# A change to a kernel

A Trainium2 kernel in raw Bass. Each change is traced through the code before it is run; then its result is given, and at the end why.

## The inputs

From the reference program:

~~~python
D_MODEL = 1024
BATCH = 1
SEQ = 256
DEPTH = 2
HEAD_DIM = 64
N_HEADS = D_MODEL // HEAD_DIM
SB_HEADS = N_HEADS // 4
DIL_HEADS = N_HEADS - SB_HEADS
DIL_PATTERNS = ((128, 1), (512, 4), (2048, 16))
DIL_GROUP_HEADS = DIL_HEADS // len(DIL_PATTERNS)
OUT_WIDTH = (SB_HEADS + DIL_GROUP_HEADS) * HEAD_DIM
BLOCK = 128
N_BUCKETS = 32
MAX_DISTANCE = 2048
D_FF = 2816
RWKV_HEAD = 64
RWKV_HEADS = D_MODEL // RWKV_HEAD
D_DECAY_LORA = 64
D_AAA_LORA = 64
D_GATE_LORA = 160
NORM_EPS = 1e-6
GN_EPS = 64e-5
NEG_INF = -1e30
N_EVEN = (DEPTH + 1) // 2
N_ODD = DEPTH // 2
D_PLE = 256
D_POOL = 512
D_CONV = D_MODEL - D_POOL
POOL_WINDOWS = (2, 4, 8, 16)
N_POOL_GROUPS = len(POOL_WINDOWS)
POOL_GROUP_DIM = D_POOL // N_POOL_GROUPS
CONV_WIDTH = 31
D_IN_PROJ = D_POOL + 2 * D_CONV
D_FF_DENSE = 2816
N_EXPERTS = 8
TOP_K = 2
D_FF_EXPERT = 3584
N_DENSE = (DEPTH + 1) // 2
N_MOE = DEPTH // 2
DEEPNORM_ALPHA = (2.0 * DEPTH) ** 0.25
DEEPNORM_BETA = (8.0 * DEPTH) ** -0.25
def setup_inputs(seed=0):
    out = dict(first_inputs(seed))
    for name, value in second_inputs(seed + 1).items():
        if name != "x":
            out[name + "_2"] = value
    return out
def setup_inputs(seed=0):
    import zlib
    import numpy as np
    out = dict(_drawn_inputs(seed))
    spreads = {}
    factors = {'attn_q_norm': 7.901,
     'attn_k_norm': 7.716,
     'rw_w1': 8.0,
     'rw_w2': 8.0,
     'rw_a2': 2.903,
     'rw_kk': 80.579,
     'rw_lnx_b': 8.0,
     'pool_scale_2': 23.347,
     'conv_b_2': 6.582,
     'conv_ln_g_2': 27.573,
     'conv_ln_b_2': 29.994}
    for name, (base, spread) in spreads.items():
        noise = np.random.default_rng([zlib.crc32(name.encode()), seed]).standard_normal(out[name].shape)
        drawn = base * np.exp(spread * noise) if base else spread * noise
        out[name] = __import__('jax').numpy.asarray(drawn.astype(out[name].dtype))
    for name, factor in factors.items():
        out[name] = (out[name] * factor).astype(out[name].dtype)
    return out
~~~

## The kernel

This version passes the check below. Parts that the changes do not touch are left out, as marked.

~~~python
from contextlib import ExitStack
import numpy as np
import concourse.bass as bass
from concourse import mybir
F32 = mybir.dt.float32
F32R = mybir.dt.float32r
ALU = mybir.AluOpType
ACT = mybir.ActivationFunctionType
AX_X = mybir.AxisListType.X
P = 128
D = 1024
T = 256
KT = D // P
TT = T // P
D_FF = 2816
D_FF_EXPERT = 3584
N_EXPERTS = 8
CHUNK = 256
# ... lines 19 to 42 left out
HALVES = 4
# ... lines 44 to 86 left out
    before = (row < col).astype(np.float32)
# ... lines 88 to 115 left out
def stream_order():
    order = []
    def several(name, first, n, split=True):
        order.extend((name, i, split) for i in range(first, first + n))
    def ffn(gate, up, down, first, n, before_last=None):
        for i in range(n + 1):
            if i < n:
                order.extend([(gate, first + i, True), (up, first + i, True)])
            if i == n and before_last is not None:
# ... lines 125 to 128 left out
    ffn("ffn_w_gate", "ffn_w_up", "ffn_w_down", 0, n_ffn)
    several("attn_w_in", 0, 12)
    several("attn_w_out", 0, 2)
    ffn("ffn_w_gate", "ffn_w_up", "ffn_w_down", n_ffn, n_ffn)
    ffn("ffn_w_gate", "ffn_w_up", "ffn_w_down", 2 * n_ffn, n_ffn)
# ... lines 134 to 140 left out
    ffn("ffn_w_gate", "ffn_w_up", "ffn_w_down", 3 * n_ffn, n_ffn)
    for layer in range(2):
# ... lines 143 to 148 left out
        if layer == 0:
            ffn("dense_w1_2", "dense_w3_2", "dense_w2_2", 0, n_ffn, ("ple_w_2", 0, True))
# ... lines 151 to 187 left out
class Kernel:
    def __init__(self, nc, ctx, dram, out):
# ... lines 190 to 203 left out
        self.w_hi, self.w_hi_scratch = sb_rounded("weights_hi", HALVES * HALF)
        self.w_lo, self.w_lo_scratch = sb_rounded("weights_lo", HALVES * HALF)
        source, scratch = sb_rounded("source", 2 * KT * T)
        self.source = source[:, 0:KT * T], source[:, KT * T:2 * KT * T]
# ... lines 208 to 243 left out
        self.src_hi, self.src = track("source_hi_ready"), track("source_ready")
# ... lines 245 to 247 left out
        self.ffn, self.all = FfnTracks(track, "ffn"), FfnTracks(track, "all")
# ... lines 249 to 273 left out
        self.half = {(*stream[n][:2], s): j for j, (n, s) in enumerate(self.halves)}
# ... lines 275 to 280 left out
        first = min(n for n, (name, _, _) in enumerate(self.stream) if name.startswith("exp_"))
        self.first_wide = first
        turn = [RAW_SLOTS + i for i in range(MORE_SLOTS)] + [(first - len(AFTER_MIXES) + i) % RAW_SLOTS for i in range(RAW_SLOTS)]
        self.slot, self.landing, self.before = [], [], []
# ... lines 285 to 314 left out
    def weights(self, j):
        at = slice((j % HALVES) * HALF, (j % HALVES + 1) * HALF)
        return self.w_hi[:, at], self.w_lo[:, at]
    def taken(self, name, i, part=1):
        return self.w_read, self.half[name, i, part] + 1
# ... lines 320 to 324 left out
def ahead(k, name, i, part, done, most=HALVES):
    n = k.unit[name, i]
    if part is None:
        before = [j for j, (m, _) in enumerate(k.halves) if m < n]
        upto = len(before) + HALVES
    else:
        upto = k.half[name, i, part] + most
# ... lines 332 to 334 left out
def split_hi(k, name, i, part=None, most=HALVES):
    for j in ahead(k, name, i, part, k.hi_done, most):
# ... lines 337 to 340 left out
        if j >= HALVES:
            k.act.wait_ge(k.w_read, j - HALVES + 1)
        k.act.copy(k.weights(j)[0], raw_half(k, j)).then_inc(k.w_hi_ready, 1)
        k.hi_done = j + 1
def split_lo(k, name, i, part=None, most=HALVES):
    for j in ahead(k, name, i, part, k.lo_done, most):
        hi, lo = k.weights(j)
        k.dve.wait_ge(k.w_hi_ready, j + 1)
        k.dve.tensor_tensor(lo, raw_half(k, j), hi.bitcast(F32), ALU.subtract).then_inc(k.w_ready, 1)
        k.lo_done = j + 1
def split_both(split, k, name, i):
    split(k, name, i, 0)
    split(k, name, i, 1)
def mm(k, dst, lhsT, rhs, start, stop, shared=False):
    return k.pe.matmul(dst, lhsT, rhs, start=start, stop=stop, skip_group_check=shared)
def mm3(k, dst, w, at, src, src_at, start, stop, shared, moving_weights=False):
    for i, (a, b) in enumerate(((0, 0), (0, 1), (1, 0))):
        lhsT, rhs = (src[b][:, src_at], w[a][:, at]) if moving_weights else (w[a][:, at], src[b][:, src_at])
        ins = mm(k, dst, lhsT, rhs, start and i == 0, stop and i == 2, shared)
    return ins
def source_hi(k, fill, i, piece, width=T, src_hi=None):
    src_hi = src_hi or k.src_hi
    k.act.copy(blk(k.source[0], i, width), piece).then_inc(*src_hi.step((fill, i)))
def source_lo(k, fill, i, piece, width=T, src_hi=None, src=None):
    src_hi, src = src_hi or k.src_hi, src or k.src
    k.dve.wait_ge(*src_hi.at((fill, i)))
    k.dve.tensor_tensor(blk(k.source[1], i, width), piece, blk(k.source[0], i, width).bitcast(F32),
                        ALU.subtract).then_inc(*src.step((fill, i)))
# ... lines 369 to 379 left out
def root_scalar(k, f, bank, n, eps):
    k.act.wait_ge(*k.norm_sums.at((f, "square")))
    k.act.activation(k.std[:, :], k.bank[bank][:, 0:T], ACT.Sqrt, bias=k.con(eps),
                     scale=1.0 / n).then_inc(*k.norm_roots.step((f, "std")))
# ... lines 384 to 438 left out
def token_norm_vector(k, f, z, centred, ready, by_halves=False):
# ... lines 440 to 447 left out
    def scale(q):
# ... lines 449 to 459 left out
    if by_halves:
# ... lines 461 to 464 left out
        scale(0)
        scale(2)
        spread(0)
        spread(1)
        scale(1)
        scale(3)
# ... lines 471 to 476 left out
    scale(0)
    stats(3)
    moments(1)
    scale(2)
    spread(1)
    scale(1)
    scale(3)
def token_norm_scalar(k, f, tt):
    n = TokenNorm(k)
    k.act.wait_ge(*k.normed.at((f, "moments", tt)))
    k.act.activation(n.std[tt], n.var[tt], ACT.Sqrt, bias=k.con("eps_ln"), scale=1.0)\
# ... lines 488 to 502 left out
def token_turned_scalar(k, f, banks, bias, high, step):
    for kt in range(KT):
        k.act.wait_ge(*k.norm_sums.at((f, "turned", kt // 2)))
        k.act.activation(high(kt), turned(k, banks, kt), ACT.Identity, bias=k.col(bias, f[1] * KT + kt),
                         scale=1.0).then_inc(*step(kt))
def turned_low_vector(k, fill, f, banks, bias, high, low, kt):
    k.dve.wait_ge(*k.src_hi.at((fill, kt | 1)))
    k.dve.scalar_tensor_tensor(low(kt), turned(k, banks, kt), k.col(bias, f[1] * KT + kt), high(kt).bitcast(F32),
                               ALU.add, ALU.subtract).then_inc(*k.src.step((fill, kt)))
def norm_to_x_vector(k, f, centred, order=(0, 1, 2, 3)):
    n = TokenNorm(k)
    _, bias = norm_rows(k, f)
    for q in order:
        tt, c = divmod(q, 2)
        k.dve.wait_ge(*k.normed.at((f, "centred", q)))
        k.dve.scalar_tensor_tensor(quarter(k.x, q), quarter(centred, q), n.rstd[tt], quarter(bias, c), ALU.mult, ALU.add)\
            .then_inc(*k.x_normed.step((f, q)))
def add_x_tensor(k, start):
    for q in range(4):
        mm(k, k.bank[q][:, :], k.con("alpha_ident"), quarter(k.x, q), start, False, True)
def split_x_scalar(k, fill, x_ready, f, src_hi=None):
# ... lines 524 to 531 stand in the diff
        ready(kt)
        mm(k, bank[:, :], w[0][:, at], k.source_pairs[:, 2 * kt * T:2 * (kt + 1) * T], kt == 0, False, True)
    k.pe.wait_ge(k.w_ready, j + 1)
    for kt, at in tiles:
        ins = mm(k, bank[:, 0:T], w[1][:, at], ffn_source(k, 0, kt), False, kt == KT - 1, True)
    return ins
def unit_banks(k, i):
    return [[k.bank[(4 if i else 0) + 2 * b + part] for part in range(2)] for b in range(2)]
def ffn_tensor(k, f, tr, names, first, n, late=False):
    gate_name, up_name, down_name = names
    for i in range(n):
        banks = unit_banks(k, i)
        for part, name in ((0, gate_name), (1, up_name)):
            for s in range(2):
                j = k.half[name, first + i, s]
                k.pe.wait_ge(k.w_hi_ready, j + 1)
                for b in range(2):
# ... lines 549 to 554 left out
                    ins = both_parts(k, banks[b][part], k.weights(j), j, tiles,
                                     lambda kt: k.pe.wait_ge(*k.src.at((f, kt))) if awaited else None)
# ... lines 557 to 563 left out
        if i > 0 and late:
            down_tensor(k, f, tr, down_name, first, i - 1, n)
        elif i > 0:
            down_tokens_tensor(k, f, tr, down_name, first, i - 1, n, True)
    if late:
        down_tensor(k, f, tr, down_name, first, n - 1, n)
    else:
        k.pe.wait_ge(*tr.hidden.at((f, n - 1, 1, "bank")))
        per_layer_input_tensor(k, 0)
        last_down_tokens_tensor(k, f, tr, down_name, first + n - 1, n - 1)
def down_tokens_tensor(k, f, tr, name, first, i, n, with_x=False):
    for b in range(2):
        j = k.half[name, first + i, b]
# ... lines 577 to 589 left out
def last_down_tokens_tensor(k, f, tr, name, u, i, taken=2):
    halves = [k.half[name, u, b] for b in range(2)]
    k.pe.wait_ge(k.w_ready, halves[1] + 1)
    k.pe.wait_ge(*tr.hidden.at((f, i, 1, "lo")))
    for q in range(4):
# ... lines 595 to 599 left out
        if q < 3 or not taken:
            ins.then_inc(*tr.down.step((f, q)))
    if taken:
        ins.then_inc(k.w_read, taken)
def down_tensor(k, f, tr, name, first, i, n):
    for b in range(2):
        j = k.half[name, first + i, b]
# ... lines 607 to 617 left out
def ffn_scalar(k, f, tr, names, first, n, late=False):
    gate_name, up_name, down_name = names
# ... lines 620 to 627 left out
    for i in range(n):
        first_late = late and i == 0
        split_both(split_hi, k, gate_name, first + i)
        split_hi(k, up_name, first + i, 0)
        k.act.wait_ge(*k.taken(gate_name, first + i))
# ... lines 633 to 637 left out
        for b in range(2):
            k.act.wait_ge(*(tr.products.at((f, i)) if b == 0 else k.taken(up_name, first + i)))
# ... lines 640 to 643 left out
        for b in range(2):
            j = 2 * (i % 2) + b
            k.act.wait_ge(*tr.hidden.at((f, i, b, "product")))
            if i >= 2:
                k.act.wait_ge(*k.taken(down_name, first + i - 2))
            k.act.copy(blk(k.hidden[0], j), blk(k.act_buf, j)).then_inc(*tr.gates.step((f, i, b, "hi")))
        if i > 0:
            split_both(split_hi, k, down_name, first + i - 1)
    if late:
        split_both(split_hi, k, down_name, first + n - 1)
    else:
        split_hi(k, "ple_w_2", 0, 0)
        split_hi(k, down_name, first + n - 1, 0)
def ffn_vector(k, f, tr, names, first, n, late=False):
    gate_name, up_name, down_name = names
# ... lines 659 to 667 left out
    for i in range(n):
        split_both(split_lo, k, gate_name, first + i)
        split_lo(k, up_name, first + i, 0)
# ... lines 671 to 675 left out
        split_lo(k, up_name, first + i, 1)
# ... lines 677 to 686 left out
            j = 2 * (i % 2) + b
            piece = blk(k.act_buf, j)
            k.dve.wait_ge(*tr.gates.at((f, i, b, "silu")))
            k.dve.wait_ge(*tr.hidden.at((f, i, b, "up" if late else "bank")))
            k.dve.tensor_tensor(piece, piece, blk(k.xn, j), ALU.mult).then_inc(*tr.hidden.step((f, i, b, "product")))
        for b in range(2):
            j = 2 * (i % 2) + b
            k.dve.wait_ge(*tr.gates.at((f, i, b, "hi")))
            k.dve.tensor_tensor(blk(k.hidden[1], j), blk(k.act_buf, j), blk(k.hidden[0], j).bitcast(F32), ALU.subtract)\
                .then_inc(*tr.hidden.step((f, i, b, "lo")))
# ... lines 697 to 714 stand in the diff
DENSE_NAMES = ("dense_w1_2", "dense_w3_2", "dense_w2_2")
EXPERT_IN, EXPERT_DOWN = "exp_in_2", "exp_w2_2"
FFN_UNITS = D_FF // CHUNK
EXPERT_UNITS = D_FF_EXPERT // CHUNK
def half_ffn_tensor(k, which):
    ffn_tensor(k, f"half{which}", k.ffn, FFN_NAMES, which * FFN_UNITS, FFN_UNITS, True)
def half_ffn_scalar(k, which, before):
    f = f"half{which}"
    for i in range(KT):
        if before is not None:
# ... lines 725 to 728 left out
        elif i == 2:
            split_hi(k, "ffn_w_gate", 0, 0, 1)
        elif i == KT // 2:
            k.act.wait_ge(k.x_landed[1], 16)
        k.act.activation(ffn_source(k, 0, i), blk(k.x, i), ACT.Copy,
                         scale=k.col("ffn_norm", which * KT + i)).then_inc(*k.src_hi.step((f, i)))
    if which == 0:
        for most in (2, 3):
            split_hi(k, "ffn_w_gate", 0, 0, most)
    squares_scalar(k, f, k.x, KT, lambda i: None)
# ... lines 739 to 747 stand in the diff
        k.dve.scalar_tensor_tensor(ffn_source(k, 1, i), blk(k.x, i), k.col("ffn_norm", which * KT + i),
# ... lines 749 to 755 stand in the diff
    n = KT // 2
    k.pool.wait_ge(*k.norm_roots.at((f, "square", KT - 1)))
    while n > 0:
        k.pool.tensor_tensor(k.sq[:, 0:n * T], k.sq[:, 0:n * T], k.sq[:, n * T:2 * n * T], ALU.add)\
            .then_inc(*k.square_sum.step((f, n)))
        k.pool.wait_ge(*k.square_sum.at((f, n)))
        n //= 2
def project_tensor(k, name, i, bank, fill=None, tokens_first=False, between=None, blocks=1):
    for s in range(2):
        jh = k.half[name, i, s]
        k.pe.wait_ge(k.w_ready, jh + 1)
        for j in range(2):
            for k4 in range(KT // 2):
                kt = s * KT // 2 + k4
                if fill is not None and j == 0:
                    k.pe.wait_ge(*k.src.at((fill, kt // blocks)))
# ... lines 772 to 778 left out
        if s == 0 and between is not None:
# ... lines 780 to 862 left out
def attention_out_tensor(k, u, s, blocks):
    j = k.half["attn_w_out", u, s]
    k.pe.wait_ge(k.w_ready, j + 1)
    k.pe.wait_ge(*k.src.at(("merged", MERGED_AT + 2 * u + s)))
    at = slice((MERGED_AT + 2 * u + s) * T, (MERGED_AT + 2 * u + s + 1) * T)
    for c in blocks:
# ... lines 869 to 872 left out
    if KT - 1 in blocks:
# ... lines 874 to 945 left out
def attention_scalar(k):
    a = AttentionTiles(k)
    for i in range(KT):
        k.act.wait_ge(*k.x_added.at(("half0", i)))
        k.act.activation(blk(k.source[0], i), blk(k.x, i), ACT.Copy, scale=k.col("mix_norm", i))\
            .then_inc(*k.src_hi.step(("attn", i)))
    squares_scalar(k, "attn", k.x, KT, lambda i: None)
    k.act.mul(a.minus, k.con("ident"), -1.0).then_inc(*k.at_act.step("minus"))
    for i in range(12):
        split_hi(k, "attn_w_in", i, 0)
        if i == 3:
            for h in range(SB_HEADS):
                soft = a.slot[h][:, 0:N_LOGIT]
                k.act.wait_ge(*k.at_act.at(("exp", h)))
                k.act.activation(soft, soft, ACT.Ln, bias=k.con("one"), scale=1.0).then_inc(*k.at_act.step(("ln", h)))
# ... lines 961 to 963 left out
        if i == 1:
            root_scalar(k, "attn", SUMS_BANK, D, "eps_rms")
            k.act.activation(a.std_of_token, k.bank[SUMS_BANK][:, T:T + TT], ACT.Sqrt, bias=k.con("eps_rms"), scale=1.0 / D)\
                .then_inc(*k.norm_roots.step(("attn", "std_of_token")))
        bank = k.bank[unit_bank(i)]
        if i in BY_TOKENS:
            k.act.wait_ge(*k.taken("attn_w_in", i))
# ... lines 971 to 973 left out
            for tt in range(TT):
                ins = k.act.activation(a.V[:, tt * D + block * T:tt * D + (block + 1) * T], bank[:, tt * T:(tt + 1) * T],
                                       ACT.Copy, scale=a.rstd_of_token[:, tt:tt + 1])
            ins.then_inc(*k.at_act.step(("unit", i)))
        elif i >= 2:
            k.act.wait_ge(*k.taken("attn_w_in", i))
# ... lines 980 to 983 left out
        if i == 2:
# ... lines 985 to 988 left out
            for h in range(SB_HEADS):
                soft = a.slot[h][:, 0:N_LOGIT]
                k.act.wait_ge(*k.at_act.at(("abs", h)))
                k.act.activation(soft, soft, ACT.Exp, scale=-1.0).then_inc(*k.at_act.step(("exp", h)))
# ... lines 993 to 997 left out
        for u in NORM_AFTER.get(i, ()):
# ... lines 999 to 1001 left out
            k.act.activation(a.norm_tiles(u)[0], k.bank[6 + u % 2][:, :], ACT.Sqrt, scale=1.0 / HEAD)\
# ... lines 1003 to 1025 left out
    for u in range(2):
        split_both(split_hi, k, "attn_w_out", u)
def dilated_exp_scalar(k, a, j):
    for tt in (1, 0):
        width, w4 = N_GROUPS * P * (tt + 1), a.task(j, tt)
        small = w4[:, 2 * N_GROUPS * T:2 * N_GROUPS * T + 4]
        k.act.wait_ge(*k.at_dve.at(("least", j, tt)))
        k.act.activation(w4[:, 0:width], w4[:, 0:width], ACT.Exp, bias=small[:, 1:2], scale=1.0,
                         accum_out=small[:, 2:3]).then_inc(*k.at_act.step(("exp", j, tt)))
def dilated_turn_scalar(k, a, j):
    for tt in (1, 0):
        n, pt = N_GROUPS * (tt + 1), a.task(j, tt)[:, N_GROUPS * T:2 * N_GROUPS * T]
        for p0 in range(0, n, 4):
            m = min(4, n - p0)
            k.act.wait_ge(*k.at_mm.at(("turned", j, tt, p0 // 4)))
            k.act.copy(pt[:, p0 * P:(p0 + m) * P], task_banks(k, j, tt)[p0 // 4][:, 0:m * P])\
                .then_inc(*k.at_act.step(("turned", j, tt, p0 // 4)))
# ... lines 1043 to 1048 stand in the diff
            .then_inc(*k.src.step(("attn", i)))
    for i in range(12):
        split_lo(k, "attn_w_in", i, 0)
        if i == 3:
            k.dve.wait_ge(k.tables_landed, 48)
            for h in range(SB_HEADS):
                soft, plus, between = (a.slot[h][:, n * N_LOGIT:(n + 1) * N_LOGIT] for n in range(3))
                k.dve.wait_ge(*k.at_act.at(("ln", h)))
                k.dve.scalar_tensor_tensor(plus, k.bank[h][:, 0:N_LOGIT], 0.0, soft, ALU.max, ALU.add)\
                    .then_inc(*k.at_dve.step(("plus", h)))
            for h in range(SB_HEADS):
# ... lines 1060 to 1071 left out
        split_lo(k, "attn_w_in", i, 1)
# ... lines 1073 to 1090 left out
                                       ALU.mult).then_inc(*k.at_dve.step(("normed", u)))
    dilated_share_vector(k, a, 0)
    dilated_logits_vector(k, a, 1)
    for i in range(2):
        source_lo(k, "merged", MERGED_AT + i, blk(a.merged, i))
    dilated_share_vector(k, a, 1)
    dilated_logits_vector(k, a, 2)
    dilated_share_vector(k, a, 2)
    dilated_logits_vector(k, a, 3)
    source_lo(k, "merged", MERGED_AT + 2, blk(a.merged, 2))
    dilated_share_vector(k, a, 3)
# ... lines 1102 to 1110 stand in the diff
        k.dve.scalar_tensor_tensor(blk(k.x, c), k.bank[OUT_BANKS[c // 2]][:, (c % 2) * T:(c % 2 + 1) * T], 1.0, blk(k.x, c),
                                   ALU.mult, ALU.add).then_inc(*k.x_added.step(("attn", c)))
def dilated_logits_vector(k, a, j):
    for tt in (1, 0):
        n_keys = P * (tt + 1)
        width, per_bank = N_GROUPS * n_keys, min(N_GROUPS, 512 // n_keys)
        w4 = a.task(j, tt)
        small = w4[:, 2 * N_GROUPS * T:2 * N_GROUPS * T + 4]
        off = (j * N_GROUPS * N_LOGIT) + (0 if tt == 0 else N_GROUPS * P)
        k.dve.wait_ge(*k.at_mm.at(("logits", j, tt)))
# ... lines 1121 to 1211 left out
def rwkv_project_tensor(k, t, use, name, u, which):
# ... lines 1213 to 1215 left out
    for j in range(2):
        for kt in range(KT):
            if j == 0 and u == 0:
                k.pe.wait_ge(*k.rw_dve.at((which, kt)))
            ins = mm(k, bank[:, j * T:(j + 1) * T], w[:, kt * CHUNK + j * P:kt * CHUNK + (j + 1) * P],
                     blk(t.xm[which], kt), kt == 0, kt == KT - 1)
# ... lines 1222 to 1263 left out
def wo_tensor(k, t, u, blocks):
    w = k.raw_unit("rw_wo", u)
    if 0 in blocks:
        k.pe.wait_ge(*k.landed(k.unit["rw_wo", u]))
        claim_bank(k, ("wo", u))
    for kt in blocks:
# ... lines 1270 to 1300 left out
def rwkv_tensor(k):
# ... lines 1302 to 1306 left out
    for i, which in enumerate((MIX_W, MIX_A)):
        for kt in range(KT):
            k.pe.wait_ge(*k.rw_dve.at((which, kt)))
            ins = mm(k, use_bank(k, ("lora", i))[0:HEAD, 0:T], w_in[:, (i * KT + kt) * HEAD:(i * KT + kt + 1) * HEAD],
                     blk(t.xm[which], kt), kt == 0, kt == KT - 1)
# ... lines 1312 to 1343 left out
    for blocks in (range(KT - 2 * PAIRS, KT - PAIRS), range(KT - PAIRS, KT)):
        for v in range(4):
            for _ in wo_tensor(k, t, v, blocks):
# ... lines 1347 to 1370 left out
def rwkv_scalar(k):
# ... lines 1372 to 1380 left out
    for i, (dst, offset) in enumerate(((t.ld, "rw_w0"), (t.a, "rw_a0"))):
        for c in range(0, KT, 2):
            n = 4 * i + c // 2
            k.act.wait_ge(*(k.raw_taken.at(("lora_out", 0)) if n == 7 else k.rw_mm.at(("out", n))))
            for j in range(2):
                ins = k.act.activation(blk(dst, c + j), use_bank(k, ("out", n))[:, j * T:(j + 1) * T], ACT.Sigmoid,
                                       bias=k.col(offset, c + j), scale=1.0)
# ... lines 1388 to 1393 left out
    for u in range(UNITS):
        k.act.wait_ge(*ve.at(("before", u)))
        k.act.activation(unit_of(t.grow, u), unit_of(t.cum, u), ACT.Exp, scale=DECAY_SCALE)
        k.act.activation(unit_of(t.ld, u), unit_of(t.ld, u), ACT.Exp, scale=DECAY_SCALE)
        k.act.activation(unit_of(t.cum, u), unit_of(t.cum, u), ACT.Exp, scale=-DECAY_SCALE)\
# ... lines 1399 to 1482 left out
def rwkv_vector(k):
# ... lines 1484 to 1492 left out
    def mixed(which):
        for kt in range(KT):
            dve.scalar_tensor_tensor(blk(t.xm[which], kt), blk(t.xx, kt), k.col("rw_mix", which * KT + kt),
                                     blk(k.xn, kt), ALU.mult, ALU.add).then_inc(*k.rw_dve.step((which, kt)))
# ... lines 1497 to 1528 left out
    split_lo(k, "rw_wo", 3)
# ... lines 1530 to 1548 left out
N_MAT = 2 * TT
C = RW_CHUNK
QUADRANTS = ((0, 0), (1, 1), (0, 1), (1, 0))
def half_columns(z, size, which):
    return z.rearrange("p (q w b) -> p q w b", w=2, b=size)[:, :, which, :]
# ... lines 1554 to 1559 left out
        first, second = t.homes[slot]
# ... lines 1561 to 1571 left out
        self.S = [t.states[:, (slot * 4 + i) * HEAD:(slot * 4 + i + 1) * HEAD] for i in range(4)]
# ... lines 1573 to 1585 left out
def pair_tensor(k, t, kt, slot):
# ... lines 1587 to 1593 left out
    for s in range(TT):
        for i, src in enumerate((z.bt, z.kt_)):
            for h, c in QUADRANTS:
                at = (2 * s + i) * P
                mm(k, z.b[h][part(c), at:at + P].rearrange("p (w t) -> p w t", w=2), src[part(h), chunk_columns(s, c)],
# ... lines 1599 to 1613 left out
    for li, size in enumerate(LEVELS):
# ... lines 1615 to 1629 left out
        elif 1 < li < 4:
            dst, src = (("BH", z.bt), ("KH", z.kt_))[li - 2]
            pe.wait_ge(*g.at((kt, dst)))
            for s in range(TT):
                ins = pe.transpose(b1[:, s * P:(s + 1) * P], src[:, s * P:(s + 1) * P], ident)
# ... lines 1635 to 1696 left out
def pair_scalar(k, t, kt, slot):
# ... lines 1698 to 1732 left out
    act.activation(z.y2, b0[:, 0:T], ACT.Sqrt, bias=k.con("eps_gn"), scale=1.0 / HEAD).then_inc(*a.step((kt, "std")))
    yield
def pair_vector(k, t, kt, slot):
# ... lines 1736 to 1741 left out
    for h in range(2):
        half = 2 * N_MAT * C
        dve.wait_ge(*p.at((kt, "sc", 1, 1, h, 1 - h)))
        dve.tensor_tensor(z.sc_cols[:, h * half:(h + 1) * half].rearrange("p (m x) -> p m x", m=N_MAT),
# ... lines 1746 to 1758 left out
    for li, size in enumerate(LEVELS):
        last = li == len(LEVELS) - 1
        if earlier is not None:
# ... lines 1762 to 1821 left out
def pair_gpsimd(k, t, kt, slot):
# ... lines 1823 to 1826 left out
    def hat(src, name):
        src3 = src.rearrange("p (c t) -> p c t", t=C)
# ... lines 1829 to 1885 left out
def mixer_tensor(k, layer):
    t = MixerTiles(k)
    f = ("conv", layer)
    for q, u in enumerate(IN_ORDER):
        if q >= 4:
            k.pe.wait_ge(*k.mix_act.at((layer, "in", q - 4)))
        project_tensor(k, "w_in_2", 6 * layer + u, 4 + q % 4, ("mix", layer) if q == 0 else None, blocks=1 + layer)
# ... lines 1893 to 1919 left out
    for half in range(2):
        j = k.half["conv_pw_2", layer, half]
        k.pe.wait_ge(k.w_ready, j + 1)
        for c in range(4):
            for k2 in range(2):
                kt = 2 * half + k2
                if c == 0:
                    k.pe.wait_ge(*k.src.at((f, kt)))
# ... lines 1928 to 1933 left out
    halves = [k.half["w_out_2", 4 * layer + 3, s] for s in range(2)]
# ... lines 1935 to 1944 left out
def mixer_out_tensor(k, layer, v, s, fill):
    j, kt = k.half["w_out_2", 4 * layer + v, s], 2 * v + s
    k.pe.wait_ge(k.w_ready, j + 1)
    k.pe.wait_ge(*k.src.at((fill, 3 if v < 2 else 1)))
# ... lines 1949 to 1954 left out
def mixer_scalar(k, layer):
# ... lines 1956 to 1959 left out
    if layer == 0:
        split_x_scalar(k, ("mix", 0), k.x_added, "half3")
        norm_rows_load(k, ("ln2", 0))
    norm_rows_load(k, ("ln1", layer))
    for q, u in enumerate(IN_ORDER):
        split_both(split_hi, k, "w_in_2", 6 * layer + u)
        bank, two = k.bank[4 + q % 4], slice(2 * (u % 2) * T, 2 * (u % 2) * T + 2 * T)
        k.act.wait_ge(*k.taken("w_in_2", 6 * layer + u))
# ... lines 1968 to 1976 left out
    for g in range(4):
        k.act.wait_ge(*(k.mix_mm.at((layer, "pool", g)) if g < 3 else k.raw_taken.at(("pool_w_2", layer))))
        k.act.activation(blk(k.source[0], g), k.bank[g][:, 0:T], ACT.Copy, scale=k.col("pool_scale_2", layer * 4 + g))\
            .then_inc(*k.src_hi.step((("pool", layer), g)))
# ... lines 1981 to 1988 left out
    for g in range(4):
        k.act.wait_ge(*k.mix_dve.at((layer, "scaled", g)))
        k.act.activation(blk(t.y, g), blk(t.y, g), ACT.Silu, bias=k.col("conv_ln_b_2", layer * 4 + g), scale=1.0)\
            .then_inc(*k.mix_act.step((layer, "silu", g)))
        k.act.wait_ge(*k.mix_act.at((layer, "silu", g)))
        k.act.copy(blk(k.source[0], 4 + g), blk(t.y, g)).then_inc(*k.src_hi.step((f, g)))
    split_hi(k, "w_out_2", 4 * layer + 1, 1)
    split_both(split_hi, k, "conv_pw_2", layer)
    k.act.wait_ge(*k.taken("conv_pw_2", layer))
    for u in range(2):
        k.act.copy(blk(k.source[0], 2 + u, 2 * T), k.bank[6 + u][:, :]).then_inc(*k.src_hi.step((("point", layer), u)))
    split_both(split_hi, k, "w_out_2", 4 * layer + 2)
    k.act.wait_ge(k.p_landed, 16 * (layer + 1))
    k.act.copy(k.p_parts[0], p_tile(k)).then_inc(*k.src_hi.step(("p", layer)))
# ... lines 2003 to 2008 left out
    if layer == 0:
        token_turned_scalar(k, f, LN1_BANKS, "ln1_b_2", lambda i: ffn_source(k, 0, i), lambda i: k.src_hi.step(("dense", i)))
# ... lines 2011 to 2022 left out
                    k.dve.wait_ge(*k.mix_dve.at((layer, "v", g)))
                    ins = k.dve.tensor_scalar(y, tap, w, k.col("conv_b_2", layer * 4 + g), ALU.mult, ALU.add)
                else:
                    k.dve.wait_ge(*k.mix_dve.at((layer, "tap", g, j - 1)))
                    ins = k.dve.scalar_tensor_tensor(y, tap, w, y, ALU.mult, ALU.add)
                ins.then_inc(*k.mix_dve.step((layer, "tap", g, j)))
                yield
def some(steps, n):
    for _ in range(n):
        next(steps, None)
# ... lines 2033 to 2039 stand in the diff
        split_lo(k, "w_in_2", 6 * layer + u, 0)
        some(taps, 8 if q > 3 else 0)
        split_lo(k, "w_in_2", 6 * layer + u, 1)
        some(taps, 8 if q == 4 else 0)
        if u >= 4:
            k.dve.wait_ge(*k.mix_act.at((layer, "in", q)))
            for g in (2 * (u - 4), 2 * (u - 4) + 1):
                k.dve.tensor_tensor(t.vp[:, g, PAD_CONV:VP], blk(t.val, g), blk(t.gate, g), ALU.mult)\
                    .then_inc(*k.mix_dve.step((layer, "v", g)))
    some(taps, 2 * (CONV_WIDTH - TE_TAPS) - 24)
    split_lo(k, "pool_w_2", layer)
    for g in range(4):
        k.dve.wait_ge(*k.src_hi.at((("pool", layer), g)))
        k.dve.scalar_tensor_tensor(blk(k.source[1], g), k.bank[g][:, 0:T], k.col("pool_scale_2", layer * 4 + g),
                                   blk(k.source[0], g).bitcast(F32), ALU.mult, ALU.subtract)\
            .then_inc(*k.src.step((("pool", layer), g)))
    some(taps, 2 * (CONV_WIDTH - TE_TAPS))
    split_lo(k, "w_out_2", 4 * layer, 0)
# ... lines 2058 to 2065 left out
    split_lo(k, "w_out_2", 4 * layer, 1)
# ... lines 2067 to 2070 left out
    split_lo(k, "w_out_2", 4 * layer + 1, 0)
    for g in range(4):
        k.dve.wait_ge(*k.src_hi.at((f, g)))
        k.dve.tensor_tensor(blk(k.source[1], 4 + g), blk(t.y, g), blk(k.source[0], 4 + g).bitcast(F32), ALU.subtract)\
            .then_inc(*k.src.step((f, g)))
    split_lo(k, "w_out_2", 4 * layer + 1, 1)
    split_both(split_lo, k, "conv_pw_2", layer)
    for u in range(2):
        source_lo_wide(k, ("point", layer), u, 2 + u, k.bank[6 + u][:, :])
    split_both(split_lo, k, "w_out_2", 4 * layer + 2)
    k.dve.wait_ge(*k.src_hi.at(("p", layer)))
    k.dve.tensor_tensor(k.p_parts[1], p_tile(k), k.p_parts[0].bitcast(F32), ALU.subtract).then_inc(*k.src.step(("p", layer)))
    split_lo(k, "w_out_2", 4 * layer + 3, 0)
    f = ("ln1", layer)
    token_norm_vector(k, f, lambda q: k.bank[q][:, :], t.z,
                      lambda q: k.dve.wait_ge(*(k.mix_mm.at((layer, "out", q)) if q < 3 else k.taken("w_out_2", 4 * layer + 3))))
# ... lines 2087 to 2091 left out
def source_lo_wide(k, fill, i, at, piece):
    k.dve.wait_ge(*k.src_hi.at((fill, i)))
    k.dve.tensor_tensor(blk(k.source[1], at, 2 * T), piece, blk(k.source[0], at, 2 * T).bitcast(F32), ALU.subtract)\
        .then_inc(*k.src.step((fill, i)))
def mixer_gpsimd(k, layer):
    t = MixerTiles(k)
    if layer == 0:
        k.pool.wait_ge(*k.x_added.at(("rwkv", KT - 1)))
        k.pool.wait_ge(k.w_ready, k.half["ffn_w_up", 3 * FFN_UNITS, 1] + 1)
# ... lines 2101 to 2131 left out
def per_layer_input_tensor(k, layer, taken=1):
    for s in range(2):
        j = k.half["ple_w_2", layer, s]
        k.pe.wait_ge(k.w_ready, j + 1)
        k.pe.wait_ge(*k.src.at(("p", layer)))
# ... lines 2137 to 2141 left out
        if taken == 1 or s == 1:
            ins.then_inc(k.w_read, taken)
def gate_products_tensor(k, layer, u, s, tt):
    c, j, ins = u // 2, k.half["ple_gate_w_2", 4 * layer + u, s], None
# ... lines 2146 to 2151 left out
def per_layer_tensor(k, layer):
    f = ("ln2", layer)
    token_norm_tensor(k, f, (dense_z, moe_z)[layer](k), gate_turn_banks(layer))
    for u in range(3):
        for s in range(2):
            k.pe.wait_ge(k.w_ready, k.half["ple_gate_w_2", 4 * layer + u, s] + 1)
            if u < 2:
                k.pe.wait_ge(*k.src.at((f, 3 if u == 0 else 5 + 2 * s)))
# ... lines 2160 to 2162 left out
    k.pe.wait_ge(k.w_ready, k.half["ple_gate_w_2", 4 * layer + 3, 1] + 1)
# ... lines 2164 to 2183 left out
def per_layer_scalar(k, layer):
# ... lines 2185 to 2189 left out
    token_turned_scalar(k, f, banks, "ln2_b_2", lambda i: blk(k.source[0], i), lambda i: k.src_hi.step((f, i)))
    for u in range(4):
        if u < 3:
            split_both(split_hi, k, "ple_gate_w_2", 4 * layer + u)
        else:
            split_hi(k, "ple_gate_w_2", 4 * layer + u, 0)
        if u % 2:
            for tt in range(TT):
                q = 2 * tt + u // 2
                k.act.wait_ge(*(k.ple_mm.at(layer) if u == 3 and tt == 0 else k.taken("ple_gate_w_2", 4 * layer + u)))
                k.act.activation(quarter(gate, q), k.bank[GATE_BANKS[layer][q]][:, :], ACT.Sigmoid)\
                    .then_inc(*k.ple_act.step((layer, q)))
    if layer == 0:
        for pair in range(KT // 2):
            k.act.wait_ge(*k.mix_mm.at(("x", pair)))
            k.act.copy(blk(k.source[0], pair, 2 * T), k.bank[banks[pair]][:, :]).then_inc(*k.src_hi.step((("mix", 1), pair)))
def per_layer_vector(k, layer):
    gate, prod = per_layer_tiles(k)
    f, z, banks = ("ln2", layer), (dense_z, moe_z)[layer](k), gate_turn_banks(layer)
    if layer == 0:
        u = FFN_UNITS - 1
        token_norm_vector(k, f, lambda q: k.bank[q][:, :], z,
                          lambda q: k.dve.wait_ge(*tokens_done(k, "dense", k.ffn, DENSE_NAMES[2], u, q)))
    else:
        token_norm_vector(k, f, lambda q: quarter(z, q), z, lambda q: None, True)
    for kt in range(KT):
        turned_low_vector(k, f, f, banks, "ln2_b_2", lambda i: blk(k.source[0], i), lambda i: blk(k.source[1], i), kt)
        if kt == 3:
            split_lo(k, "ple_gate_w_2", 4 * layer, 0, 2)
    norm_to_x_vector(k, f, z, (0, 2, 1, 3))
    for u in range(4):
        if u < 3:
            split_both(split_lo, k, "ple_gate_w_2", 4 * layer + u)
        else:
            split_lo(k, "ple_gate_w_2", 4 * layer + u, 0)
# ... lines 2225 to 2234 left out
    if layer == 0:
        for pair in range(KT // 2):
            source_lo_wide(k, ("mix", 1), pair, pair, k.bank[banks[pair]][:, :])
# ... lines 2238 to 2242 left out
        self.logits, self.order, self.first, self.second = (small[:, i * TT * E:(i + 1) * TT * E] for i in range(4))
# ... lines 2244 to 2274 left out
    first, second = t.chosen[:, 0:E], t.chosen[:, E:2 * E]
# ... lines 2276 to 2306 left out
        chained(k.dve.tensor_reduce(i1, eq, AX_X, ALU.min), ("first", n))
# ... lines 2308 to 2340 left out
    before = k.hi_done, k.lo_done
# ... lines 2342 to 2352 left out
    after = k.hi_done, k.lo_done
# ... lines 2354 to 2357 left out
def all_products_tensor(k, i):
    tr = k.all
    banks = [k.bank[4 + 2 * (i % 2)], k.bank[5 + 2 * (i % 2)]]
    for q in range(4):
        j = k.half[EXPERT_IN, 2 * i + q // 2, q % 2]
# ... lines 2363 to 2399 left out
def all_scalar(k):
# ... lines 2401 to 2408 left out
    for i in range(KT):
        source_hi(k, "all", i, blk(k.sq, i), src_hi=k.all_src_hi)
    n = E * EXPERT_UNITS
    tr = k.all
    for i in range(n):
        for u in (2 * i, 2 * i + 1):
            split_both(split_hi, k, EXPERT_IN, u)
        for b in range(2):
            j = 2 * (i % 2) + b
            piece = blk(k.act_buf, j)
            k.act.wait_ge(*(tr.products.at(("all", i)) if b == 0 else k.taken(EXPERT_IN, 2 * i + 1)))
# ... lines 2420 to 2423 left out
            if i >= 2:
                k.act.wait_ge(*k.taken(EXPERT_DOWN, i - 2))
            k.act.copy(blk(k.hidden[0], j), piece).then_inc(*tr.gates.step(("all", i, b, "hi")))
        if i > 0:
            split_both(split_hi, k, EXPERT_DOWN, i - 1)
    last_splits(k, split_hi, 2)
    last_splits(k, split_hi)
def all_vector(k):
    t = MoeTiles(k)
    k.dve.wait_ge(*k.own_dve.at(("gathered", 0, 3)))
    for i in range(KT):
        source_lo(k, "all", i, blk(k.sq, i), src_hi=k.all_src_hi, src=k.all_src)
    k.dve.wait_ge(*k.spread_act.at(E - 2))
    n = E * EXPERT_UNITS
    tr = k.all
    for i in range(n):
        for u in (2 * i, 2 * i + 1):
            split_both(split_lo, k, EXPERT_IN, u)
# ... lines 2442 to 2452 left out
        if i > 0:
            split_both(split_lo, k, EXPERT_DOWN, i - 1)
    last_splits(k, split_lo, 2)
# ... lines 2456 to 2462 left out
    last_splits(k, split_lo)
# ... lines 2464 to 2518 left out
def own_gather_scalar(k, t, p, spare):
    mt, sc = k.own_mm, k.own_act
    if p >= 2:
        k.act.wait_ge(*k.taken(EXPERT_IN, 2 * (2 * p - 2) * EXPERT_UNITS - 1))
# ... lines 2523 to 2545 left out
def own_gather_vector(k, t, p):
    if p >= 2:
        k.dve.wait_ge(*k.taken(EXPERT_IN, 2 * (2 * p - 2) * EXPERT_UNITS - 1))
# ... lines 2549 to 2552 left out
def own_tensor(k):
# ... lines 2554 to 2558 left out
    def products(n, part):
        e, i = divmod(n, EXPERT_UNITS)
        bank = k.bank[4 + n % 2]
        for s in range(2):
            j = k.half[EXPERT_IN, 2 * n + part, s]
# ... lines 2564 to 2579 left out
    def down(n):
        e, i = divmod(n, EXPERT_UNITS)
        y0 = 2 * (e % 2)
        for s in range(2):
            j = k.half[EXPERT_DOWN, n, s]
# ... lines 2585 to 2593 left out
    def last_down():
        halves = [k.half[EXPERT_DOWN, last, s] for s in range(2)]
# ... lines 2596 to 2636 left out
def own_scalar(k):
# ... lines 2638 to 2640 left out
    def turn(n, spare):
        spare += 1
        k.act.wait_ge(*mt.at(("turned", n)))
        if n >= 2:
            k.act.wait_ge(*k.taken(EXPERT_DOWN, n - 2))
        k.act.copy(blk(k.hidden[0], n % 2), k.bank[6 + spare % 2][:, 0:T]).then_inc(*sc.step(("hidden", n)))
        return spare
    def down(n):
        e, i = divmod(n, EXPERT_UNITS)
        if n < last:
            split_both(split_hi, k, EXPERT_DOWN, n)
        else:
            last_splits(k, split_hi)
        if i == EXPERT_UNITS - 1:
            k.act.wait_ge(*(k.taken(EXPERT_DOWN, n) if n < last else mt.at("y0")))
# ... lines 2656 to 2658 left out
            for c in range(2):
                if c == 1 and n == last:
                    k.act.wait_ge(*k.taken(EXPERT_DOWN, n))
                k.act.activation(t.y_own[e % 2][0][:, c * 512:(c + 1) * 512], k.bank[2 * (e % 2) + c][:, :], ACT.Copy,
                                 scale=t.own_gate[e % 4]).then_inc(*sc.step(("y", e, c)))
    last = E * EXPERT_UNITS - 1
    for n in range(last + 1):
        e, i = divmod(n, EXPERT_UNITS)
        split_both(split_hi, k, EXPERT_IN, 2 * n)
        if n > 0:
            spare = turn(n - 1, spare)
        split_both(split_hi, k, EXPERT_IN, 2 * n + 1)
        k.act.wait_ge(*k.taken(EXPERT_IN, 2 * n + 1))
# ... lines 2672 to 2684 left out
def own_vector(k):
# ... lines 2686 to 2709 left out
    for n in range(last + 1):
        e, i = divmod(n, EXPERT_UNITS)
        split_both(split_lo, k, EXPERT_IN, 2 * n)
        if n > 0:
            spare = turn(n - 1, spare)
        split_both(split_lo, k, EXPERT_IN, 2 * n + 1)
# ... lines 2716 to 2720 left out
        if n > 0:
            split_both(split_lo, k, EXPERT_DOWN, n - 1)
# ... lines 2723 to 2730 left out
    last_splits(k, split_lo)
# ... lines 2732 to 2737 left out
def tensor_program(k):
# ... lines 2739 to 2747 left out
    ffn_tensor(k, "dense", k.ffn, DENSE_NAMES, 0, FFN_UNITS)
# ... lines 2749 to 2753 left out
def scalar_program(k):
# ... lines 2755 to 2768 left out
    ffn_scalar(k, "dense", k.ffn, DENSE_NAMES, 0, FFN_UNITS)
    per_layer_scalar(k, 0)
    mixer_scalar(k, 1)
    moe_scalar(k)
    per_layer_scalar(k, 1)
    for q in (0, 2, 1, 3):
        tt, c = divmod(q, 2)
        k.act.wait_ge(*k.x_added.at((("ple", 1), q)))
        k.act.dma_start(k.out[tt * P:(tt + 1) * P, c * WIDE:(c + 1) * WIDE], quarter(k.x, q)).then_inc(k.out_written, 16)
    k.act.wait_ge(k.out_written, 16 * 4)
def vector_program(k, tile_limit):
# ... lines 2780 to 2787 stand in the diff
    ffn_vector(k, "dense", k.ffn, DENSE_NAMES, 0, FFN_UNITS)
    per_layer_vector(k, 0)
    mixer_vector(k, 1)
    moe_vector(k, tile_limit)
    per_layer_vector(k, 1)
def gpsimd_program(k):
    half_ffn_gpsimd(k, 0)
    attention_gpsimd(k)
    half_ffn_gpsimd(k, 1)
    half_ffn_gpsimd(k, 2)
# ... lines 2798 to 2807 left out
def sync_program(k):
    for n, (name, i, _) in enumerate(k.stream):
        if (name, i) in AFTER_MIXES:
            k.sp.wait_ge(*k.raw_taken.at(AFTER_MIXES[name, i][0:2]))
        elif k.before[n] is not None:
            before_name, before_i, split = k.stream[k.before[n]]
            if split:
                k.sp.wait_ge(k.w_ready, k.half[before_name, before_i, 1] + 1)
# ... lines 2816 to 2821 left out
        src = k.dram[name][i]
        rows, cols = src.shape
        if n == 0:
            k.sp.dma_start(k.raw_slots[0][:, 0:HALF], src[:, 0:HALF]).then_inc(k.first_landed, 16)
            k.sp.dma_start(k.raw_slots[0][:, HALF:UNIT], src[:, HALF:UNIT]).then_inc(k.slot_landed[0], 16)
            continue
        k.sp.dma_start(k.raw_slots[k.slot[n]][0:rows, 0:cols], src).then_inc(k.slot_landed[k.slot[n]], 16)
# ... lines 2829 to 2851 left out
def lay_out(inp):
# ... lines 2853 to 2870 left out
    for name in ("ffn_w_down", "attn_w_out", "dense_w2_2", "exp_w2_2", "ple_w_2", "w_out_2"):
# ... lines 2872 to 2898 left out
def kernel(**inputs):
# ... lines 2900 to 2903 left out
    dram = {name: nc.dram_tensor(f"in_{name}", a.shape, mybir.dt.from_np(a.dtype), kind="ExternalInput").ap()
# ... lines 2905 to 2909 left out
~~~

## The check

Each version is built for the chip and then run in the instruction-level simulator with its race detector on. The run must end, and the outputs must be finite and agree with the reference within bounds. A version can fail by a data race, a semaphore race, a deadlock, NaN or inf, wrong values, a read of memory that it has not written, or a refusal by the build. The simulator fills memory that was never written with NaN and refuses most reads of bytes that still belong to an earlier tile.

## Change 1, to the kernel above

~~~diff
--- before.py
+++ after.py
@@ -524,8 +524,10 @@
     for i in range(KT):
         k.act.wait_ge(*x_ready.at((f, i)))
         source_hi(k, fill, i, blk(k.x, i), src_hi=src_hi)
-def split_x_vector(k, fill, src_hi=None, src=None):
+def split_x_vector(k, fill, src_hi=None, src=None, residual=None):
     for i in range(KT):
+        if residual is not None and i % (KT // 2) == 0:
+            residual(range(i, i + KT // 2))
         source_lo(k, fill, i, blk(k.x, i), src_hi=src_hi, src=src)
 def both_parts(k, bank, w, j, tiles, ready):
     for kt, at in tiles:
@@ -697,18 +699,21 @@
         if i > 0:
             split_both(split_lo, k, down_name, first + i - 1)
     if late:
-        split_both(split_lo, k, down_name, first + n - 1)
+        split_lo(k, down_name, first + n - 1, 0)
+        split_lo(k, down_name, first + n - 1, 1, HALVES - 1)
     else:
         split_lo(k, "ple_w_2", 0, 0)
         split_lo(k, down_name, first + n - 1, 0)
 def down_done(k, f, tr, names, first, n, c):
     return tr.down.at((f, c // 2)) if c < KT - 2 else k.taken(names[2], first + n - 1)
-def residual_vector(k, f, tr, names, first, n, scale):
-    for c in range(KT):
+def residual_vector(k, f, tr, names, first, n, scale, blocks=range(KT)):
+    for c in blocks:
         if c % 2 == 0:
             k.dve.wait_ge(*down_done(k, f, tr, names, first, n, c))
         k.dve.scalar_tensor_tensor(blk(k.x, c), k.bank[c // 2][:, (c % 2) * T:(c % 2 + 1) * T], scale, blk(k.x, c),
                                    ALU.mult, ALU.add).then_inc(*k.x_added.step((f, c)))
+def half_ffn_residual(k, which, blocks):
+    residual_vector(k, f"half{which}", k.ffn, FFN_NAMES, which * FFN_UNITS, FFN_UNITS, 0.5, blocks)
 def tokens_done(k, f, tr, name, u, q):
     return tr.down.at((f, q)) if q < 3 else k.taken(name, u)
 FFN_NAMES = ("ffn_w_gate", "ffn_w_up", "ffn_w_down")
@@ -739,9 +744,11 @@
     if which == 0:
         k.act.wait_ge(k.consts_landed, 16)
     ffn_scalar(k, f, k.ffn, FFN_NAMES, which * FFN_UNITS, FFN_UNITS, True)
-def half_ffn_vector(k, which):
+def half_ffn_vector(k, which, residual=None):
     f = f"half{which}"
     for i in range(KT):
+        if residual is not None and i % (KT // 2) == 0:
+            residual(range(i, i + KT // 2))
         if which == 0 and i == 2:
             split_lo(k, "ffn_w_gate", 0, 0, 1)
         k.dve.wait_ge(*k.src_hi.at((f, i)))
@@ -749,7 +756,6 @@
                                    ffn_source(k, 0, i).bitcast(F32), ALU.mult, ALU.subtract)\
             .then_inc(*k.src.step((f, i)))
     ffn_vector(k, f, k.ffn, FFN_NAMES, which * FFN_UNITS, FFN_UNITS, True)
-    residual_vector(k, f, k.ffn, FFN_NAMES, which * FFN_UNITS, FFN_UNITS, 0.5)
 def half_ffn_gpsimd(k, which):
     squares_gpsimd(k, f"half{which}")
 def squares_gpsimd(k, f):
@@ -1043,6 +1049,8 @@
 def attention_vector(k):
     a = AttentionTiles(k)
     for i in range(KT):
+        if i % (KT // 2) == 0:
+            half_ffn_residual(k, 0, range(i, i + KT // 2))
         k.dve.wait_ge(*k.src_hi.at(("attn", i)))
         k.dve.scalar_tensor_tensor(blk(k.source[1], i), blk(k.x, i), k.col("mix_norm", i),
                                    blk(k.source[0], i).bitcast(F32), ALU.mult, ALU.subtract)\
@@ -1102,9 +1110,9 @@
     source_lo(k, "merged", MERGED_AT + 3, blk(a.merged, 3))
     split_both(split_lo, k, "attn_w_out", 0)
     split_lo(k, "attn_w_out", 1, 0)
-    for c in range(KT):
+def attention_residual(k, blocks):
+    for c in blocks:
         if c == KT - 2:
-            split_lo(k, "attn_w_out", 1, 1)
             k.dve.wait_ge(*k.taken("attn_w_out", 1))
         elif c % 2 == 0:
             k.dve.wait_ge(*k.at_mm.at(("out", c // 2)))
@@ -2033,7 +2041,7 @@
 def mixer_vector(k, layer):
     t = MixerTiles(k)
     if layer == 0:
-        split_x_vector(k, ("mix", 0))
+        split_x_vector(k, ("mix", 0), residual=lambda blocks: half_ffn_residual(k, 3, blocks))
     k.dve.wait_ge(*k.mix_pool.at((layer, "zeroed")))
     taps = taps_vector(k, t, layer)
     for q, u in enumerate(IN_ORDER):
@@ -2780,8 +2788,9 @@
     k.dve.memset(k.mean[:, 0:1], 0.0).then_inc(k.start_zero, 1)
     half_ffn_vector(k, 0)
     attention_vector(k)
-    half_ffn_vector(k, 1)
-    half_ffn_vector(k, 2)
+    half_ffn_vector(k, 1, lambda blocks: attention_residual(k, blocks))
+    half_ffn_vector(k, 2, lambda blocks: half_ffn_residual(k, 1, blocks))
+    half_ffn_residual(k, 2, range(KT))
     rwkv_vector(k)
     half_ffn_vector(k, 3)
     mixer_vector(k, 0)
~~~

### Trace

1. Hunks in order.
 - `split_x_vector` gains `residual`, called at i = 0 and 4. It touches `k.x`, `source[1]`, `src`.
 - The late end of `ffn_vector`: the part 1 split of the last down unit gets `most = HALVES - 1`.
 - `residual_vector` gains `blocks`, and `half_ffn_residual` wraps it. They touch banks 0 to 3, `k.x`, `x_added`.
 - `half_ffn_vector` gains `residual`, called at i = 0 and 4, and loses its own closing residual.
 - `attention_vector` runs half 0's residual in two groups.
 - The attention tail becomes `attention_residual`, without `split_lo(k, "attn_w_out", 1, 1)`. It touches `OUT_BANKS`, `x_added`.
 - `mixer_vector` passes half 3's residual for layer 0.
 - `vector_program`: half 1 carries the attention residual, half 2 carries half 1's, and half 2's own runs whole before `rwkv_vector`.

2. Is each residual still issued exactly once, in order? Half 0's runs in `attention_vector`, attention's in half 1, half 1's in half 2, half 2's before rwkv, half 3's in `split_x_vector`. Each covers `range(0, 4)` and `range(4, 8)`, or all eight. The steps `(f, c)` stay in order c = 0..7, and no other `x_added` step comes between the groups. The names resolve at call time. The counts close.

3. Does the shortened late split lose a half? Let down's last unit have halves d and d+1. `split_lo(..., 0)` has `upto = d + 4`, so by its end d and d+1 are split, and nothing past d+3. `split_lo(..., 1, HALVES - 1)` has `upto = d + 1 + 3 = d + 4`, so it adds nothing. Both down halves are ready, so PE can finish. The old code could go on to d+4, whose high part needs `w_read >= d + 1`. That half now comes with the next phase's split. For half 1 followed by half 2, the stream gives `ffn_w_gate` unit 22 the halves d+2 and d+3, already low-split before any residual. This fact matters in steps 8 and 9.

4. Does the missing `split_lo(k, "attn_w_out", 1, 1)` strand PE? With halves a and a+1 for unit 1, `split_lo(k, "attn_w_out", 1, 0)` reaches `upto = a + 4` and so includes a+1. `attention_out_tensor` waits `k.w_ready, j + 1` with j at most a+1, which is met. Only a+4 is deferred, and half 1's `split_both(split_lo, k, gate_name, first + i)` takes it up. `taken("attn_w_out", 1)` can therefore be reached, and this suspicion does not become a deadlock.

5. Can the two-group order form a cycle with ScalarE? First group: DVE steps `x_added` for 0..3, ScalarE writes high blocks 0..3, and DVE waits `src_hi` for 0..3 and writes the low blocks. Then DVE does `residual(range(4, 8))`, whose waits are on PE finishing the previous down. That work needs the down halves of step 3 and hidden blocks already finished by DVE. ScalarE's block 4 waits for `x_added` 4, which DVE issues before waiting for `src_hi` 4. No cycle appears in the printed lines. The deferred d+4 split is not needed by that down either.

6. Are the `source[1]` writes still safe before the last down has been fully taken? DVE has waited for `tr.down` of pair 0. The Trainium skill's tensor engine page says matmuls start and complete in program order, so the product matmuls that read the old source have finished by then. Down itself reads `hidden`. The writes of `source[1]` close through `src_hi` and that down wait. `x` block c is written by the residual before ScalarE's matching `x_added` wait.

7. Are banks 0 to 3 still protected against the next phase? Take half 1 followed by half 2. The residual reads `k.bank[c // 2]`: c = 0,1 bank 0; c = 2,3 bank 1; c = 4,5 bank 2; c = 6,7 bank 3.
 PE's unit 0 of half 2 uses `(4 if i else 0) + 2 * b + part`, so gate goes to bank 0 for b = 0 and bank 2 for b = 1; up goes to 1 and 3.
 Before the change, DVE issued all eight residual operations before the first `src` step of half 2, so PE's wait for `(f, 0)` covered every bank read.
 Now DVE's order is residual 0,1,2,3; low 0,1,2,3 with `src` steps; residual 4,5,6,7; low 4..7. The step `("half2", 3)` comes before the reads of banks 2 and 3.

8. Does PE reach bank 2 without source blocks 4 to 7? The printed loops are `for s in range(2)`, then `k.pe.wait_ge(k.w_hi_ready, j + 1)`, then `for b in range(2)`. Two weight halves per gate unit, with both b inside each, mean that s divides the contraction: s = 0 holds kt 0..3 and s = 1 holds kt 4..7. The tile list itself is in lines left out, but its `kt == 0` start and `kt == KT - 1` stop in `both_parts` fit this division.
 Trip s = 0, b = 0: waits up to `src` 3, matmuls into bank 0, then `k.pe.wait_ge(k.w_ready, j + 1)` with j = d+2, already met by step 3.
 Trip s = 0, b = 1: kt = 0 issues `mm(k, bank[:, :], ..., kt == 0, ...)` over all 512 columns of bank 2. The needed source blocks are again only 0..3. No wait printed on this path covers `x_added` for c = 4 or 5.

9. Could some indirect wait order it? `w_hi_ready` comes from ScalarE, whose split of half d+2 precedes half 2's source work. `w_ready` for d+2 precedes residual 0 on DVE. `src` up to 3 precedes residual 4. None comes after DVE's reads of bank 2. Lines 549 to 554 could hold a further wait, but they are unchanged, and the passing code needed none here because `src` 0 already covered all reads.
 DVE reads `k.bank[2][:, 0:T]` and `[:, T:2T]` for c = 4,5 while PE may be overwriting the same bank. The PSUM page of the Trainium skill treats a TensorE write and a VectorE read of one bank and quadrant at the same time as a collision, with wrong data possible. Favourable timing (eight matmuls into bank 0 first) orders nothing.

10. Remaining handovers. The mixer's first unit goes to bank `4 + q % 4` = 4 and needs all eight source blocks before the next unit, so banks 0 to 3 are not met early. Attention's first unit uses one bank and also needs kt 4..7 before it ends; `unit_bank` is left out, so nothing is claimed. Attention to half 1 has the same two-group shape, but `OUT_BANKS` is left out. Half 2 to rwkv keeps the whole residual first. Operand kinds are unchanged from the old residual instruction, so the build has nothing new to refuse.

11. Weighing. Counts, splits and cycles close. The one fault found is the lost ordering between the residual reads of bank 2 in half 2 and PE's first gate matmul for b = 1. That write is unordered on every schedule, and a race detector would be expected to report it before any altered values reach the output check. The doubt that remains is a wait hidden in the left-out tile lines. The forecast is a data race on a PSUM bank.

Verdict before the run: it fails with a data race (chance of passing: 24 in 100).

### Result

The version failed with a data race.

~~~text
RaceCondition: Single-core race (core 0)
WRITE(source) without proper synchronization with prior op READ(source) which is PE instruction #2042, but this WRITE is only synchronized with PE instructions through #2030.
Prior Instruction I-2430 :  PE Matmult out=[dt.float32@bank1_set+256:[[512, 128], [1, 256]]] in=[dt.float32r@source_set+1792:[[4096, 128], [1, 256]], dt.float32r@weights_lo_set+1920:[[4096, 128], [1, 128]]] start_tensor_calc=False stop_tensor_calc=True tile_size=(128, 128) tile_position=(0, 0)  update:S[weights_taken]++1
Current Instruction I-41658 : DVE TensorScalarPtr wait:S[source_hi_ready]>=24 out=[dt.float32r@source_set+1792:[[4096, 128], [1, 256]]] in=[dt.float32@x_T_set+768:[[2048, 128], [1, 256]], dt.float32@params_set+11:[[530, 128], [1, 1]], dt.float32@source_set+1536:[[4096, 128], [1, 256]]] op0=AluOpType.mult reverse0=False op1=AluOpType.subtract reverse1=False apply_transpose=False is_tensor_scalar_addr=False is_scalar_tensor_tensor=True is_tensor_tensor_scan=False negate_second_output=False  update:S[source_ready]++1
~~~

## Trying a fix

The current line is `half_ffn_vector` at i = 3 of half 1: `x_T_set+768`, `source_set+1536` and output `+1792` are x, high and low block 3. PE #2042 is the prior read, attention's last c = 7 product of high block `MERGED_AT + 3`, the same bytes. The residual for c = 0..3 covers PE only through #2030, twelve matmuls earlier. The change's `i % (KT // 2) == 0` put the `taken` wait after this write. The second group must precede low block 3. Steps 7 to 9 hold besides: half 2 can overwrite bank 2 early. The message's bank 1 for c = 7 shows that attention's output shares half 1's banks, likely bank 0 too, so `src` 0 is too weak. PE must await the last `x_added` step before unit 0; the source preparation still overlaps the output matmuls.

~~~diff
--- before.py
+++ after.py
@@ -723,4 +723,6 @@
 EXPERT_UNITS = D_FF_EXPERT // CHUNK
 def half_ffn_tensor(k, which):
+    if which in (1, 2):
+        k.pe.wait_ge(*k.x_added.at(("attn" if which == 1 else "half1", KT - 1)))
     ffn_tensor(k, f"half{which}", k.ffn, FFN_NAMES, which * FFN_UNITS, FFN_UNITS, True)
 def half_ffn_scalar(k, which, before):
@@ -748,6 +750,6 @@
     f = f"half{which}"
     for i in range(KT):
-        if residual is not None and i % (KT // 2) == 0:
-            residual(range(i, i + KT // 2))
+        if residual is not None and i in (0, KT // 2 - 1):
+            residual(range(KT // 2) if i == 0 else range(KT // 2, KT))
         if which == 0 and i == 2:
             split_lo(k, "ffn_w_gate", 0, 0, 1)
~~~

Low block 3 now follows the `taken` wait inside the second residual group, and PE's first gate matmul follows every residual read of the old banks. Counts and step order stay the same. The new PE wait needs only DVE work that depends on PE matmuls already issued, so no cycle is visible. The remaining risk is the shortened late split before `rwkv_vector`, whose neighbouring code is left out, or a second handover fault in the mixer. A pass is more likely than not. Chance of passing: 72 in 100.

The patched version passed the check.

The pass confirms the order on SBUF `source`: the second group precedes low block 3. The bank hazard was never reported, and bank 0 for attention's pair 2 guesses at the left-out `OUT_BANKS`. "PE must await the last `x_added` step" is too strong: in half 2 `src` 3 now likely covers bank 2. So in half 2 the PE wait likely adds order that is not needed, while half 1's need for it depends on `OUT_BANKS`. "The second group must precede low block 3" is too strong as well: a wait for `taken("attn_w_out", 1)` before that write orders it, wherever the residual operations stand. No run tested either part alone, and the patched version was not run on a chip. Low block 3's overlap is given up.

## Why change 1 failed

The rule comes from the message: a write must be ordered after the earlier read of its bytes. Before the change the whole attention residual, with `k.dve.wait_ge(*k.taken("attn_w_out", 1))` at c = 6, ran ahead of half 1. The Trainium skill's architecture page says engines run in parallel unless a semaphore orders them, so a chip could overwrite merged data before PE reads it (not run).

The trace in hindsight. Wrong cause: the trace forecast a PSUM bank 2 race in half 2, while the run stopped on SBUF `source` entering half 1.

Step 6 is false in "The writes of `source[1]` close through `src_hi` and that down wait" as a claim for every handover. It also missed that half 1's low block 3 lies at +1792, which is high block 7 in attention's layout and so not in `source[1]`. "Down itself reads `hidden`" is true, but it covers only the handovers that follow a down. Half 1 follows attention, whose out matmuls read `source`.

Step 10 dropped the attention handover over `OUT_BANKS` and never asked about `source`.

Steps 8 and 9 rest on the left-out tile lines. Their bank 2 hazard is likely real but was not reported. In the patched version PE waits for `x_added` at c = 7 before unit 0 of halves 1 and 2, so it cannot arise there.

To carry over. When a residual loop is split so that the next phase's source writes start earlier, check the last reads by the previous phase of every buffer it overwrites, at byte offsets in both layouts, and find which moved wait covered them.
